# A change to a kernel

A Trainium2 kernel in Tile. Each change is traced through the code before it is run; then its result is given, and at the end why.

## The inputs

From the reference program:

~~~python
D_MODEL = 1024
BATCH = 1
SEQ = 2048
DEPTH = 1
DEC_BATCH = 8
DEC_SEQ = 8
PAST_LEN = 16384
PAGE_SIZE = 128
D_MIX = D_MODEL
D_A = D_MIX // 2
D_B = D_MIX - D_A
A_HEADS = 4
A_HEAD_DIM = D_A // A_HEADS
A_CONV = 4
A_CHUNK = 128
B_CONV = 31
N_MEM = 256
X_HEADS = 4
X_HEAD_DIM = D_MODEL // X_HEADS
D_FF = 2816
F_CONV = 3
EPS = 1e-6
IN_COLS = 2 * D_A + 2 * A_HEADS + 2 * D_B
kernel_name = "hymba_mlstm_conformer_convffn_step"
~~~

## The kernel

This version passes the check below. Parts that the changes do not touch are left out, as marked.

~~~python
# ... lines 1 to 4 stand in the diff
from concourse.masks import make_identity
from concourse._compat import with_exitstack
F32 = mybir.dt.float32
F32R = mybir.dt.float32r
I32 = mybir.dt.int32
BF16 = mybir.dt.bfloat16
AF = mybir.ActivationFunctionType
ALU = mybir.AluOpType
AX = mybir.AxisListType
PSUM = bass.MemoryType.PSUM
DRAM = bass.MemoryType.DRAM
P = 128
D = 1024
KT = D // P
L = 2048
NB, NS = 8, 8
S = NB * NS
H = 4
DA = 512
# ... lines 24 to 29 stand in the diff
FT = FF // P
EPS = 1e-6
CH = 256
NCH = L // CH
NT = L // P
# ... lines 35 to 37 left out
C_BLOCKS = [((0, 6, 0), (384, 384)), ((6, 5, 0), (384, 256)), ((11, 5, 1), (384, 320))]
@with_exitstack
def trunk_kernel(ctx: ExitStack, tc: tile.TileContext, i: dict, o: list):
    nc = tc.nc
    V, A, G, T, SY = nc.vector, nc.scalar, nc.gpsimd, nc.tensor, nc.sync
# ... lines 43 to 48 left out
    def dram(name, shape):
        return dr.tile(shape, F32, name=name, tag=name)
# ... lines 51 to 54 left out
    def act(out, in_, func, scale=1.0, bias=0.0, accum=None):
        if accum is None:
            A.activation(out, in_, func, bias=bias, scale=scale)
        else:
            A.activation(out, in_, func, bias=bias, scale=scale, accum_out=accum)
    def stt(out, in0, s, in1, op0, op1):
        V.scalar_tensor_tensor(out=out, in0=in0, scalar=s, in1=in1, op0=op0, op1=op1)
    def tt(out, a, b, op, eng=None):
        (eng or V).tensor_tensor(out=out, in0=a, in1=b, op=op)
    def ts(out, a, s1, op0, s2=None, op1=None, eng=None):
        if op1 is None:
            (eng or V).tensor_scalar(out=out, in0=a, scalar1=s1, scalar2=None, op0=op0)
        else:
            (eng or V).tensor_scalar(out=out, in0=a, scalar1=s1, scalar2=s2, op0=op0, op1=op1)
    def rsqrt(y, v, t, eng):
        ts(y.bitcast(I32), v.bitcast(I32), -0.5, ALU.mult, 1597463007.0, ALU.add, eng)
        for _ in range(3):
# ... lines 72 to 75 left out
    def transpose(out, in_):
        n = in_.shape[0]
        T.transpose(out, in_, ident[:n, :n])
    def mm(out, lhsT, rhs, start=True, stop=True):
        T.matmul(out, lhsT, rhs, start=start, stop=stop)
    def mm3(out, w, x, first, last):
        mm(out, w[0], x[0], first, False)
        mm(out, w[0], x[1], False, False)
        mm(out, w[1], x[0], False, last)
    ab = ExitStack()
    sm = ab.enter_context(tc.tile_pool(name="sm", bufs=4))
    keeps = ExitStack()
    keep = keeps.enter_context(tc.tile_pool(name="keep", bufs=1))
    cvs = ExitStack()
    cw = cvs.enter_context(tc.tile_pool(name="cw", bufs=1))
    mc = cvs.enter_context(tc.tile_pool(name="mc", bufs=1))
    phs = ExitStack()
    xtp = big = None
    def phase(name, nx, wide, narrow):
        nonlocal xtp, big
        phs.close()
        xtp = phs.enter_context(tc.tile_pool(name="x" + name, bufs=nx, reuse_waits="tile"))
# ... lines 98 to 122 stand in the diff
        raw = xtp.tile([P, D], F32, name="xt", tag="xt")
        off = 0
        for key, ap, r in parts:
            SY.dma_start(raw[off:off + r, :P], ap)
            rows[key] = (name, off)
            off += r
        pt = tps()
        transpose(pt[:, :tot], raw[:tot, :P])
        t = cst.tile([P, tot], F32, name=name)
        V.tensor_copy(t, pt[:, :tot])
# ... lines 133 to 146 left out
    def col(key, j=0):
        name, off = rows[key]
        return cols[name][:, off + j:off + j + 1]
# ... lines 150 to 153 left out
    def load_w(pool, src, width=D, bufs=None, gain=None):
        out = []
        for c in range(0, width, 512):
            raw = sm.tile([P, 512], F32, name="raw", tag="raw", bufs=2)
            SY.dma_start(raw, src[:, c:c + 512])
            w = pool.tile([P, 2, 512], F32R, name="wt", tag="wt", bufs=bufs)
            split(w[:, 0], w[:, 1], raw, gain)
            out.append(w)
        return out
    def norm_tiles(xts, junk):
        n = len(xts)
        ss = sm.tile([P, 4], F32, name="ss", tag="ss")
        if any(nt < P for _, nt in xts):
            G.memset(ss, 1.0)
        for j, (t, nt) in enumerate(xts):
            act(junk[:nt], t[:nt], AF.Square, accum=ss[:nt, j:j + 1])
        r = sm.tile([P, 4], F32, name="r", tag="r")
        tmp = sm.tile([P, 4], F32, name="tmp", tag="tmp")
        v = sm.tile([P, 4], F32, name="v", tag="v")
        ts(v[:, :n], ss[:, :n], 1.0 / D, ALU.mult, EPS, ALU.add, G)
        rsqrt(r[:, :n], v[:, :n], tmp[:, :n], G)
        return r
    def make_h(xts, gkey, dst, tps):
        r = norm_tiles(xts, dst.rearrange("p z k n -> p (z k n)")[:, :D])
        c = 0
        for j, (t, nt) in enumerate(xts):
            act(t[:nt], t[:nt], AF.Copy, scale=r[:nt, j:j + 1])
        n = sum(nt for _, nt in xts)
        kk = 1 if gkey or n > 256 else 2
        for k in range(0, KT, kk):
            pt = tps()
            for z in range(kk):
                c = z * n
                for t, nt in xts:
                    transpose(pt[:, c:c + nt], t[:nt, (k + z) * P:(k + z + 1) * P])
                    c += nt
            pv = pt[:, :kk * n].rearrange("p (k t) -> p k t", k=kk)
            split(dst[:, 0, k:k + kk, :n], dst[:, 1, k:k + kk, :n], pv, col(gkey, k) if gkey else None)
    def load_x(p_src, s_src, ch):
        out = []
        for j in range(2):
            t = xtp.tile([P, D], F32, name="xt", tag="xt")
            SY.dma_start(t, p_src(2 * ch + j))
            out.append((t, P))
        if ch == 0:
            t = xtp.tile([P, D], F32, name="xt", tag="xt")
            SY.dma_start(t[:S], s_src)
            out.append((t, S))
        return out
    def gemm_fm(pt, wts, m0, h, n):
        for k in range(KT):
            w, c = wts[k][m0 // 512], m0 % 512
            mm3(pt[:, :n], (w[:, 0, c:c + P], w[:, 1, c:c + P]),
                (h[:, 0, k, :n], h[:, 1, k, :n]), k == 0, k == KT - 1)
    def gemm_tm(pt, a, c0, nt, wts, half):
        for k in range(KT):
            mm3(pt[:nt, :], (a[:, 0, k, c0:c0 + nt], a[:, 1, k, c0:c0 + nt]),
                (wts[k][half][:, 0], wts[k][half][:, 1]),
                k == 0, k == KT - 1)
    def htile(ch):
        if ch % 2 == 0:
            return big[0].tile([P, 2, KT, CH + S], F32R, name="ha", tag="ha")
        return big[1].tile([P, 2, KT, CH], F32R, name="hb", tag="hb")
    def split(hi, lo, src, gain=None):
        if gain is None:
            A.copy(hi, src)
            tt(lo, src, f(hi), ALU.subtract)
        else:
            act(hi, src, AF.Copy, scale=gain)
            stt(lo, src, gain, f(hi), ALU.mult, ALU.subtract)
    u_d = [[dram(f"u{c}_{b}", [P, CH]) for b in range(NCH)] for c in range(H)]
    us_d = [dram(f"us{c}", [P, NB, HB + NS]) for c in range(H)]
    to_d = [dram(f"to{t}", [P, H, P if t < NT else S]) for t in range(NT + 1)]
    ax_d = [dram(f"ax{c}", [P, H, CH]) for c in range(NCH)]
# ... lines 228 to 237 stand in the diff
    ut = wa1.enter_context(tc.tile_pool(name="ut", bufs=2, side="right", reuse_waits="tile"))
    def load_in(c0):
        return [load_w(wp1, w_in[k * P:(k + 1) * P, c0:c0 + DA], DA, gain=col("g_mix", k)) for k in range(KT)]
    b8 = keep.tile([P, 2, 8], F32, name="b8")
# ... lines 242 to 244 left out
    wg = keep.tile([P, KT, 16], F32R, name="wg")
    gall = keep.tile([P, NT, 8], F32, name="gall")
    gsm = keep.tile([S, 8], F32, name="gsm")
    axs = keep.tile([P, H, NB, 3 + NS], F32, name="axs")
# ... lines 249 to 253 left out
        st = xtp.tile([P, D], F32, name="xt", tag="xt")
        SY.dma_start(st[:24, :DA], i["state_mlstm_conv"][0].rearrange("b j c -> (b j) c"))
        pt = tps()
# ... lines 257 to 261 left out
            st = xtp.tile([P, D], F32, name="xt", tag="xt")
# ... lines 263 to 266 left out
            uh = xtp.tile([P, D], F32, name="xt", tag="xt")
# ... lines 268 to 308 left out
    def gates_tm_part(ch, xts, h, n):
        gT = gTs.pop(ch)
        pt = tps()
        for j, (_, nt) in enumerate(xts):
            transpose(pt[:nt, j * 16:(j + 1) * 16], gT[:, j * P:j * P + nt])
        pv = pt[:, :32].rearrange("p (j g) -> p j g", j=2)
# ... lines 315 to 355 left out
    wqkv = mc.tile([P, 3, H, P], F32, name="wqkv")
    for j, key in enumerate(("a_wq", "a_wk", "a_wv")):
# ... lines 358 to 362 left out
    stt_t = mc.tile([P, H, P + 1], F32, name="stt_t")
# ... lines 364 to 369 left out
        act(e, ax, AF.Exp, scale=-1.0)
# ... lines 371 to 378 left out
        ts(lf, x, 0.0, ALU.min, eng=G)
# ... lines 380 to 424 left out
    def input_part(ch):
        xts = xts0 if ch == 0 else load_x(lambda t: xp[t * P:(t + 1) * P, :], xs, ch)
# ... lines 427 to 429 left out
    cur = input_part(0)
    first_loads()
    for ch in range(NCH):
# ... lines 433 to 435 left out
        for part in order:
# ... lines 437 to 440 left out
            elif ch + 1 < NCH:
                nxt = input_part(ch + 1)
        cur = nxt
    wa1.close()
    def ln_swish(cvo, nt, c0, cat):
        pt = cvlps()
# ... lines 447 to 469 left out
    def conv_taps(ot, acc, src, c, view=lambda x: x):
        side_ = cw.tile([P, CH], F32, name="cside", tag="cside", bufs=2)[:, :ot.shape[1]]
        act(view(acc), src(0), AF.Identity, scale=col("bcw", c), bias=col("bcb", c))
        act(view(side_), src(1), AF.Copy, scale=col("bcw", H + c))
        for j in range(2, 1 + CONV_G):
            pr = cw.tile([P, CH], F32, name="cprod", tag="cprod", bufs=2)[:, :ot.shape[1]]
            act(view(pr), src(j), AF.Copy, scale=col("bcw", j * H + c))
            tt(side_, side_, pr, ALU.add, G)
        for j in range(1 + CONV_G, CONV_B):
            stt(view(acc), src(j), col("bcw", j * H + c), view(acc), ALU.mult, ALU.add)
        tt(ot, side_, acc, ALU.add)
# ... lines 481 to 488 stand in the diff
                load(ue, c)
                ot = cw.tile([P, CH], F32, name="cvo", tag="cvo", bufs=6)
                conv_taps(ot[:, :nt], acc[:, z, :nt], lambda j: src(ue, j), c, view)
                cvo.append(ot)
        with tc.high_priority() if first else nullcontext():
            for j, cat in enumerate(outs):
# ... lines 495 to 504 left out
    def conv_sample():
        def bt(x):
            return x.rearrange("p (b t) -> p b t", b=NB)
        conv_all(lambda ue, c: SY.dma_start(bt(ue), us_d[c]), S, lambda ue, j: bt(ue)[:, :, j:j + NS], bt,
                 cat_d[NT:])
    conv_block(0)
# ... lines 511 to 526 stand in the diff
    def head_tail(pool, nd, nt, w, emt):
        dn = nd[:nt, :, :, P]
        hw = pool.tile([P, 6, w, 4], F32, name="hw", tag="hw")
# ... lines 530 to 532 left out
        V.reciprocal(rd, ab_)
        for j in range(w):
            for hh in range(H):
                junk = m2.tile([P, P], BF16, name="jk", tag="jk", bufs=1)
                act(junk[:nt], nd[:nt, j, hh, :P], AF.Square, accum=ss[:, j, hh:hh + 1])
# ... lines 538 to 546 left out
        pt = mlps()
        for hh in range(H):
# ... lines 549 to 553 left out
    def conv4(acc, ext, view=lambda x: x):
# ... lines 555 to 564 left out
    QKS = (0.5, 0.5 * P ** -0.5)
    def values_of(v, nt, src):
        pt = mlps()
        for hh in range(H):
# ... lines 569 to 571 left out
    def decay(dm, k, q, Mb, a, nt, capt, qi=None):
        pm = mlps()
        for hh in range(H):
            mm(pm[:nt, hh * nt:(hh + 1) * nt], Mb[:nt, hh:hh + 1].to_broadcast([nt, nt]), negi[:nt, :nt])
        for hh in range(H):
# ... lines 577 to 581 left out
        pt = mlps()
        for hh in range(H):
# ... lines 584 to 586 left out
        pt = mlps()
        for hh in range(H):
            transpose(pt[:nt, hh * P:(hh + 1) * P], k[:, hh])
        for hh in range(H):
            act(kw[:nt, hh], pt[:nt, hh * P:(hh + 1) * P], AF.Copy, scale=wdec[:, hh:hh + 1])
    def recur(nd, qi, v, dm, kw, t):
        for pr in range(2):
# ... lines 594 to 604 left out
    def sample_mlstm():
        def stile(name, w):
            return smp.tile([P, H, w], F32, name=name + "_s", tag=name)
        with tc.tile_pool(name="smp", bufs=1, reuse_waits="tile") as smp:
# ... lines 609 to 624 left out
            mcv = xtp.tile([P, D], F32, name="xt", tag="xt")
# ... lines 626 to 687 left out
            acc = stile("acc", S)
# ... lines 689 to 697 left out
            dm, kw = stile("dm", S), stile("kw", P)
# ... lines 699 to 748 left out
            nd = smp.tile([P, 1, H, P + 1], F32, name="nd_s")
            pt = mlps()
            for hh in range(H):
                transpose(pt[:S, hh * P:(hh + 1) * P], itr[:, hh, :S])
            for hh in range(H):
                act(nd[:S, 0, hh, :P], pt[:S, hh * P:(hh + 1) * P], AF.Copy, scale=exs[:, 0, hh:hh + 1])
            V.tensor_copy(nd[:S, 0, :, P], qd)
            for pr in range(2):
                pn = mlps()
                for z in range(2):
                    hh = 2 * pr + z
                    mm(pn[:S, z * 129:z * 129 + 129], dm[:S, hh, :S], v[:S, hh])
                tt(nd[:S, 0, 2 * pr:2 * pr + 2], nd[:S, 0, 2 * pr:2 * pr + 2],
# ... lines 762 to 767 stand in the diff
        raw = xw.tile([P, KT, P], F32, name="craw", tag="xt")
        SY.dma_start(raw[:, :, :nt], cat_d[t])
        ct = ctp.tile([P, 2, KT, P], F32R, name="ct", tag="ct")
        split(ct[:, 0, :, :nt], ct[:, 1, :, :nt], raw[:, :, :nt])
        xt = xw.tile([P, D], F32, name="xt", tag="xt")
        SY.dma_start(xt[:nt], xp[t * P:(t + 1) * P, :] if t < NT else xs)
        for half in range(2):
            pt = mmps()
            gemm_tm(pt, ct, 0, nt, wout, half)
            hs = slice(half * 512, half * 512 + 512)
# ... lines 778 to 783 stand in the diff
        t = m1.tile([P, H, 3 + CH], F32, name="axe", tag="axe")
        SY.dma_start(t[:, :, 3:], ax_d[ch])
        if ch == 0:
            G.memset(t[:, :, :3], 0.0)
        else:
            SY.dma_start(t[:, :, :3], ax_d[ch - 1][:, :, CH - 3:])
# ... lines 790 to 808 stand in the diff
        t, c = 2 * ch + j, slice(j * P, j * P + P)
        v = m2.tile([P, H, P + 1], F32, name="vv", tag="vv")
        values_of(v, P, lambda hh: axe[ch][:, hh, 3 + j * P:3 + j * P + P])
        dm = m2.tile([P, H, P], F32, name="dm", tag="dm")
        qi = m2.tile([P, H, P], F32, name="qi", tag="qi")
        kw = m2.tile([P, H, P], F32, name="kw", tag="kw")
        decay(dm, k[:, :, c], q[:, :, c], Mx[:, t], av[:, t], P, cap, qi)
        weighted_k(kw, k[:, :, c], P, ex[:, 1, t])
        pend[t] = (qi, v, dm, kw, t)
    nds = {}
    def recur_part(ch, j):
# ... lines 820 to 825 stand in the diff
            qkv_part(ch)
        if ch + 1 < NCH:
            conv_part(ch + 1)
        for j in range(2):
            if 0 < ch <= NCH:
                recur_part(ch - 1, j)
            if ch < NCH:
                pre_part(ch, j)
            if ch > 1:
# ... lines 835 to 843 stand in the diff
        if ch % 2 == 0 and CONV_1A + ch // 2 - 1 in range(CONV_1A, NCH):
# ... lines 845 to 856 stand in the diff
    V.tensor_copy(n4r[:4, :P], pt[:4, :P])
    SY.dma_start(n_p[0, 0], n4r[:4, :P])
    SY.dma_start(m_p[0], m0q[0:1, NT])
    pt = mlps()
    for c in range(H):
        transpose(pt[:3, c * P:(c + 1) * P], axe[NCH - 1][:, c, CH:CH + 3])
    mcv = xtp.tile([P, D], F32, name="xt", tag="xt")
    V.tensor_copy(mcv[:3, :DA], pt[:3, :])
    SY.dma_start(mconv_p[0, 0], mcv[:3, :DA])
# ... lines 866 to 1092 stand in the diff
    carry = fc.tile([P, FT, 2], F32, name="carry")
    G.memset(carry, 0.0)
    fst = fc.tile([P, FT, 2 * NB], F32, name="fst")
    fsr = i["state_ffn_conv"][0].rearrange("b j c -> (b j) c")
    for q0 in range(0, FT, 8):
# ... lines 1098 to 1104 stand in the diff
    cy_s = fc.tile([P, FT, 2 * NB], F32, name="cy_s")
    def load_fm(src):
        w = wtp.tile([P, 2, KT, P], F32R, name="wt", tag="wt")
        raw = sm.tile([P, KT, P], F32, name="raw", tag="raw", bufs=2)
        SY.dma_start(raw, src.rearrange("(k p) m -> p k m", p=P))
        split(w[:, 0], w[:, 1], raw)
# ... lines 1111 to 1120 stand in the diff
        hcs, ti = [], 0
        for n in chunks:
            hc = f2.tile([P, 2, KT, 384], F32R, name="hc", tag="hc")
            xts, c = [], 0
            while c < n:
                tid, nt = tiles[ti]
                t = f2.tile([P, D], F32, name="xt", tag="xt", bufs=3)
                SY.dma_start(t[:nt], x2_d[tid])
                xts.append((t, nt))
                c += nt
                ti += 1
            make_h(xts, "g_ffn", hc, ftp)
            hcs.append((hc, n))
        return hcs, tiles, ntile * P, smp
    nxt = block_input(C_BLOCKS[0])
    for bi in range(len(C_BLOCKS)):
        hcs, tiles, npr, smp = nxt
        ntok = npr + (S if smp else 0)
        ys = []
        for tid, nt in tiles:
# ... lines 1141 to 1144 left out
        for gsz in UP_GROUPS:
# ... lines 1146 to 1185 left out
            for fi in range(fbase, fbase + gsz):
                w = wtp.tile([P, 2, D], F32R, name="wt", tag="wt")
                raw = sm.tile([P, D], F32, name="raw", tag="raw", bufs=2)
# ... lines 1189 to 1191 left out
            if fbase + gsz == FT and bi + 1 < len(C_BLOCKS):
                nxt = block_input(C_BLOCKS[bi + 1])
            c = 0
            for (tid, nt), yt in zip(tiles, ys):
                for half in range(2):
                    pt = fps()
                    hs = slice(half * 512, half * 512 + 512)
                    for z in range(gsz):
                        mm3(pt[:nt, :], (hts[z][:, 0, c:c + nt], hts[z][:, 1, c:c + nt]),
                            (wds[z][:, 0, hs], wds[z][:, 1, hs]), z == 0, z == gsz - 1)
                    tt(yt[:nt, hs], yt[:nt, hs], pt[:nt], ALU.add)
                c += nt
            fbase += gsz
        for (tid, nt), yt in zip(tiles, ys):
            r = norm_tiles([(yt, nt)], f2.tile([P, D], BF16, name="junk", tag="junk", bufs=1))
            stt(yt[:nt], yt[:nt], r[:nt, 0:1], nf[:nt], ALU.mult, ALU.mult)
            SY.dma_start(y_prompt[0, tid * P:(tid + 1) * P, :] if tid < NT
                         else y_sample.rearrange("b t d -> (b t) d"), yt[:nt])
# ... lines 1210 to 1216 stand in the diff
            V.tensor_copy(t[:nr, :nq * P], pt[:nr, :nq * P])
            SY.dma_start(dst[:, q0 * P:(q0 + nq) * P], t[:nr, :nq * P])
def gemm_fm_k(mm3, pt, w, h, n):
    for k in range(KT):
        mm3(pt[:, :n], (w[:, 0, k], w[:, 1, k]), (h[:, 0, k, :n], h[:, 1, k, :n]), k == 0, k == KT - 1)
_INS = ['x_prompt', 'x_sample', 'mem_prompt', 'state_mlstm_C', 'state_mlstm_n', 'state_mlstm_m',
        'state_mlstm_conv', 'state_conv', 'state_ffn_conv', 'cache_mem_k', 'cache_mem_v', 'norm_mix', 'w_in',
        'a_conv_w', 'a_conv_b', 'a_wq', 'a_wk', 'a_wv', 'a_bi', 'a_bf', 'a_hnorm', 'b_conv_w', 'b_conv_b',
        'b_ln_g', 'b_ln_b', 'w_out', 'norm_x', 'norm_mem', 'x_wq', 'x_wk', 'x_wv', 'x_wo', 'norm_ffn', 'f_wup',
        'f_conv_w', 'f_conv_b', 'f_wdown', 'norm_final']
_OUTS = [(1, L, D), (NB, NS, D),
# ... lines 1228 to 1246 left out
~~~

## The check

Each version is built for the chip and then run in the instruction-level simulator with its race detector on. The run must end, and the outputs must be finite and agree with the reference within bounds. A version can fail by a data race, a semaphore race, a deadlock, NaN or inf, wrong values, a read of memory that it has not written, or a refusal by the build. The simulator fills memory that was never written with NaN and refuses most reads of bytes that still belong to an earlier tile. Tile gives a tile its slot at its first write; tiles of one tag take their slots in the order in which the code first writes them, while other ready work may be reordered; a deadlock over slots is found when the kernel is built. The race detector takes semaphore waits and drains, with what follows from them, as order. Queue order serves between TensorE's matmuls and transposes, except in the row-tile case below; on another engine it does not order a compute instruction's write after an earlier compute instruction's read, whatever the distance. It also counts as data races, when nothing orders them, two engines on one PSUM bank and 32-partition quadrant, reads included; two matmuls from different row tiles of one tiling mode into one bank and quadrant; and two Pool instructions in which different Q7 cores both read or both write the same 16 partitions, the cores being counted from each operand's start partition. A wait on an engine's compute instruction covers its earlier compute instructions. Most reads of SBUF or PSUM bytes last written under another tensor's name are refused, padding included.

## Change 1, to the kernel above

~~~diff
--- before.py
+++ after.py
@@ -1,4 +1,5 @@
 from contextlib import ExitStack, nullcontext
+from itertools import cycle
 import concourse.bass as bass
 import concourse.tile as tile
 from concourse import mybir
@@ -24,6 +25,8 @@
 CONV_A, CONV_B, CONV_F = 4, 31, 3
 CONV_G = 8
 CONV_1A = 6
+FOLD_STEPS = 4
+PS_BANKS = {"A": 3, "B": 1, "C": 1, "D": 2, "E": 1}
 HB = CONV_B - 1
 M = 256
 FF = 2816
@@ -98,25 +101,14 @@
         if wide or narrow:
             big = [phs.enter_context(tc.tile_pool(name=f"h{name}{z}", bufs=1, reuse_waits="tile")) for z in "ab"]
     phase("1", 3, 1, 1)
-    pscs = ExitStack()
-    psc = pscs.enter_context(tc.tile_pool(name="psc", bufs=1, space=PSUM))
-    cv_tags = {"cvl": ("cvl", 1), "cva": ("cva", 2)}
-    pss = ExitStack()
-    psn = {}
-    ps = None
-    def psum(name, **bufs):
-        nonlocal ps
-        pss.close()
-        ps = pss.enter_context(tc.tile_pool(name=name, bufs=2, space=PSUM, reuse_waits="tile"))
-        psn.clear()
-        psn.update(bufs)
-    psum("ps1", mm=3, tp=2)
-    def bank(tag):
-        return lambda: ps.tile([P, 512], F32, name=tag, tag=tag, bufs=psn[tag])
-    mmps, tps, mlps, mrps, ndps, kvps = [bank(t) for t in ("mm", "tp", "ml", "mr", "nd", "kv")]
-    def cvlps():
-        tag, n = cv_tags["cvl"]
-        return psc.tile([P, 512], F32, name="cvl", tag=tag, bufs=n)
+    ps = ctx.enter_context(tc.tile_pool(name="ps", bufs=1, space=PSUM))
+    def banks(*tags):
+        turn = cycle(tags)
+        def get():
+            tag = next(turn)
+            return ps.tile([P, 512], F32, name="ps" + tag, tag=tag, bufs=PS_BANKS[tag])
+        return get
+    mmps, tps, cvlps, cvaps = banks("A"), banks("B", "C"), banks("E"), banks("D")
     rows = {}
     def vec_cols(name, parts):
         tot = sum(r for _, _, r in parts)
@@ -228,10 +220,8 @@
     cat_d = [dram(f"cat{t}", [P, KT, P if t < NT else S]) for t in range(NT + 1)]
     x1_d = [dram(f"x1_{t}", [P if t < NT else S, D]) for t in range(NT + 1)]
     x2_d = [dram(f"x2_{t}", [P if t < NT else S, D]) for t in range(NT + 1)]
-    q_d = [dram(f"q{c}", [P, KT, CH]) for c in range(NCH)]
-    qs_d = dram("qs", [P, KT, S])
-    mk_d = [dram(f"mk{t}", [P, D]) for t in range(2)]
-    mv_d = [dram(f"mv{t}", [P, D]) for t in range(2)]
+    wf_d = [dram(f"wf{k}", [P, D]) for k in range(KT)]
+    mo_d = [dram(f"mo{k}", [P, D]) for k in range(KT)]
     w_in = i["w_in"][0]
     wa1 = ExitStack()
     wp1 = wa1.enter_context(tc.tile_pool(name="wp1", bufs=32, side="right", reuse_waits="tile"))
@@ -481,8 +471,7 @@
     def conv_all(load, nt, src, view, outs, first=True):
         cvo = []
         for pr in range(2):
-            tag, n = cv_tags["cva"]
-            acc = psc.tile([P, 2, CH], F32, name="cva", tag=tag, bufs=n)
+            acc = cvaps().rearrange("p (z t) -> p z t", z=2)
             for z in range(2):
                 c = 2 * pr + z
                 ue = cw.tile([P, NB * (HB + NS)], F32, name="ue", tag="ue", bufs=2)
@@ -511,16 +500,11 @@
     conv_sample()
     for b in range(1, CONV_1A):
         conv_block(b)
-    pss.close()
-    pscs.close()
-    psc = pscs.enter_context(tc.tile_pool(name="psc2", bufs=1, space=PSUM, reuse_waits="tile"))
-    cv_tags = {"cvl": ("cv", 1), "cva": ("cv", 1)}
-    psum("ps2", ml=3, nd=1, mr=1, mm=2)
     phs.close()
-    wos = ExitStack()
-    wpo = wos.enter_context(tc.tile_pool(name="wpo", bufs=16, side="right", reuse_waits="tile"))
-    xtp = xw = wos.enter_context(tc.tile_pool(name="xw", bufs=4, side="right", reuse_waits="tile"))
-    ctp = wos.enter_context(tc.tile_pool(name="ctp", bufs=2, side="right", reuse_waits="tile"))
+    mlps, ndps, mrps, mmps, cvlps = banks("A"), banks("B"), banks("C"), banks("D"), banks("E")
+    cvaps = cvlps
+    xws = ExitStack()
+    xtp = xw = xws.enter_context(tc.tile_pool(name="xw", bufs=6, side="right", reuse_waits="tile"))
     ml = ExitStack()
     m1 = ml.enter_context(tc.tile_pool(name="m1", bufs=2, reuse_waits="tile"))
     m2 = ml.enter_context(tc.tile_pool(name="m2", bufs=2, reuse_waits="tile"))
@@ -762,6 +746,85 @@
                    pn[:S, :258].rearrange("p (z e) -> p z e", z=2), ALU.add)
             head_tail(smp, nd, S, 1, exs[:, 1:2])
             head_out(nd[:, 0], S, to_d[NT], cat_d[NT])
+    def fold_memory():
+        with tc.tile_pool(name="kva", bufs=1, side="right", reuse_waits="tile") as kva, \
+                tc.tile_pool(name="kvb", bufs=1, side="right", reuse_waits="tile") as kvb:
+            def rowt():
+                return kvb.tile([P, D], F32, name="row", tag="row", bufs=3)
+            def pairt():
+                return kvb.tile([P, 2, D], F32R, name="pair", tag="pair", bufs=2)
+            xts = []
+            for j in range(2):
+                t = xtp.tile([P, D], F32, name="xt", tag="xt")
+                SY.dma_start(t, i["mem_prompt"][0, j * P:(j + 1) * P, :])
+                xts.append((t, P))
+            hm = kva.tile([P, 2, KT, M], F32R, name="hm")
+            make_h(xts, None, hm, mmps)
+            for key, out in (("x_wk", memk_p), ("x_wv", memv_p)):
+                mT = kvb.tile([P, 2, KT, M], F32R, name="mT", tag="mT")
+                for half in range(2):
+                    hs = slice(half * 512, half * 512 + 512)
+                    yield
+                    pts = [mmps() for _ in range(2)]
+                    for k in range(KT):
+                        w = load_w(kva, i[key][0][k * P:(k + 1) * P, hs], 512, 3, gain=col("g_mem", k))[0]
+                        for j in range(2):
+                            c = slice(j * P, j * P + P)
+                            mm3(pts[j], (hm[:, 0, k, c], hm[:, 1, k, c]), (w[:, 0], w[:, 1]), k == 0, k == KT - 1)
+                    for j in range(2):
+                        t = rowt()
+                        V.tensor_copy(t[:, :512], pts[j])
+                        SY.dma_start(out[0, 0, j * P:(j + 1) * P].rearrange("m h d -> m (h d)")[:, hs], t[:, :512])
+                        pt = mmps()
+                        for k in range(4):
+                            transpose(pt[:, k * P:(k + 1) * P], t[:, k * P:(k + 1) * P])
+                        ks, js = slice(4 * half, 4 * half + 4), slice(j * P, j * P + P)
+                        split(mT[:, 0, ks, js], mT[:, 1, ks, js], pt.rearrange("p (k m) -> p k m", k=4))
+                if key == "x_wk":
+                    for r in range(KT):
+                        yield
+                        raw = rowt()
+                        SY.dma_start(raw, i["x_wq"][0][r * P:(r + 1) * P, :])
+                        wT = pairt()
+                        for half in range(2):
+                            pt = mmps()
+                            hs = slice(half * 512, half * 512 + 512)
+                            for k in range(4):
+                                transpose(pt[:, k * P:(k + 1) * P], raw[:, half * 512 + k * P:half * 512 + (k + 1) * P])
+                            split(wT[:, 0, hs], wT[:, 1, hs], pt)
+                        wf = rowt()
+                        for half in range(2):
+                            pt = mmps()
+                            for z in range(2):
+                                for kt in range(2):
+                                    k = 4 * half + 2 * z + kt
+                                    c = slice(k * P, k * P + P)
+                                    mm3(pt[:, z * M:(z + 1) * M], (wT[:, 0, c], wT[:, 1, c]),
+                                        (mT[:, 0, k], mT[:, 1, k]), kt == 0, kt == 1)
+                            act(wf[:, half * 512:half * 512 + 512], pt, AF.Copy, scale=col("g_x", r))
+                        SY.dma_start(wf_d[r], wf)
+                else:
+                    for hh in range(H):
+                        yield
+                        ws = []
+                        for kt in range(2):
+                            raw = rowt()
+                            k = 2 * hh + kt
+                            SY.dma_start(raw, i["x_wo"][0][k * P:(k + 1) * P, :])
+                            w = pairt()
+                            split(w[:, 0], w[:, 1], raw)
+                            ws.append(w)
+                        for mt in range(2):
+                            mo = rowt()
+                            for half in range(2):
+                                pt = mmps()
+                                hs = slice(half * 512, half * 512 + 512)
+                                for kt in range(2):
+                                    c = slice(mt * P, mt * P + P)
+                                    mm3(pt, (mT[:, 0, 2 * hh + kt, c], mT[:, 1, 2 * hh + kt, c]),
+                                        (ws[kt][:, 0, hs], ws[kt][:, 1, hs]), kt == 0, kt == 1)
+                                A.copy(mo[:, hs], pt)
+                            SY.dma_start(mo_d[2 * hh + mt], mo)
     wout = None
     def out_part(t):
         nt = P if t < NT else S
@@ -778,6 +841,7 @@
             tt(xt[:nt, hs], xt[:nt, hs], pt[:nt], ALU.add)
         SY.dma_start(x1_d[t], xt[:nt])
     side = sample_mlstm()
+    fold = fold_memory()
     axe = {}
     st_ = {}
     def conv_part(ch):
@@ -790,19 +854,31 @@
         axe[ch] = t
         acc = m1.tile([P, H, CH], F32, name="acc", tag="acc")
         conv4(acc, lambda c, j: t[:, c, j:j + CH])
-        st_[ch] = [acc]
+        st_[ch] = acc
     def qkv_part(ch):
-        acc, = st_[ch]
-        qk = []
+        acc = st_[ch]
+        t = m2.tile([P, H, CH], F32, name="qk", tag="qk")
+        for pr in range(2):
+            pt = mlps()
+            for z in range(2):
+                mm(pt[:, z * CH:(z + 1) * CH], wqk[:, 2 * pr + z], acc[:, 2 * pr + z])
+            act(t[:, 2 * pr:2 * pr + 2], pt.rearrange("p (h t) -> p h t", h=2), AF.Copy, scale=QKS[0] * QKS[1])
+        st_[ch] = t, acc
+    wqk = m1.tile([P, H, P], F32, name="wqk", bufs=1)
+    def fold_qk():
+        wT = []
         for j in range(2):
-            t = m2.tile([P, H, CH], F32, name="qk", tag=f"qk{j}")
-            for pr in range(2):
-                pt = mlps()
-                for z in range(2):
-                    mm(pt[:, z * CH:(z + 1) * CH], wqkv[:, j, 2 * pr + z], acc[:, 2 * pr + z])
-                act(t[:, 2 * pr:2 * pr + 2], pt.rearrange("p (h t) -> p h t", h=2), AF.Copy, scale=QKS[j])
-            qk.append(t)
-        st_[ch] = qk
+            pt = mlps()
+            for hh in range(H):
+                transpose(pt[:, hh * P:(hh + 1) * P], wqkv[:, j, hh])
+            t = m2.tile([P, 512], F32, name="wT", tag=("dm", "qi")[j])
+            V.tensor_copy(t, pt)
+            wT.append(t)
+        pt = mlps()
+        for hh in range(H):
+            c = slice(hh * P, hh * P + P)
+            mm(pt[:, c], wT[0][:, c], wT[1][:, c])
+        V.tensor_copy(wqk, pt.rearrange("p (h e) -> p h e", h=H))
     pend = {}
     def pre_part(ch, j):
         q, k = st_[ch]
@@ -820,6 +896,7 @@
         if j == 0:
             nds[ch] = m2.tile([P, 2, H, P + 1], F32, name="nd", tag="nd")
         recur(nds[ch][:, j], *pend.pop(2 * ch + j))
+    fold_qk()
     conv_part(0)
     for ch in range(NCH + 2):
         if ch < NCH:
@@ -835,9 +912,16 @@
                 head_out(nds[ch - 2][:, j], P, to_d[2 * ch - 4 + j], cat_d[2 * ch - 4 + j])
             for _ in range(2):
                 next(side, None)
+            for _ in range(FOLD_STEPS):
+                next(fold, None)
             if ch > 2:
                 out_part(2 * ch - 6 + j)
-        if ch == 0:
+        if ch == 1:
+            for _ in fold:
+                pass
+            wos = ExitStack()
+            wpo = wos.enter_context(tc.tile_pool(name="wpo", bufs=16, side="right", reuse_waits="tile"))
+            ctp = wos.enter_context(tc.tile_pool(name="ctp", bufs=2, side="right", reuse_waits="tile"))
             wout = [load_w(wpo, i["w_out"][0][k * P:(k + 1) * P, :]) for k in range(KT)]
         if 0 < ch <= NCH:
             head_tail(m2, nds[ch - 1], P, 2, ex[:, 0, 2 * ch - 2:2 * ch])
@@ -845,12 +929,15 @@
             conv_block(CONV_1A + ch // 2 - 1)
     pt = mlps()
     for hh in range(H):
-        transpose(pt[:, hh * P:(hh + 1) * P], stt_t[:, hh, :P])
+        mm(pt[:, hh * P:(hh + 1) * P], stt_t[:, hh, :P], wqkv[:, 1, hh])
     ha = m2.tile([P, H, P], F32, name="ha", tag="to")
-    V.tensor_copy(ha, pt.rearrange("p (h t) -> p h t", h=H))
+    ts(ha, pt.rearrange("p (h t) -> p h t", h=H), QKS[1], ALU.mult)
     SY.dma_start(C_p[0, 0].rearrange("h v k -> v h k"), ha)
+    pt = mlps()
+    for hh in range(H):
+        mm(pt[:, hh:hh + 1], wqkv[:, 1, hh], stt_t[:, hh, P:])
     n4 = m2.tile([P, 4], F32, name="n4", tag="n4")
-    V.tensor_copy(n4, stt_t[:, :, P])
+    ts(n4, pt[:, :4], QKS[1], ALU.mult)
     pt = mlps()
     transpose(pt[:4, :P], n4)
     n4r = xtp.tile([P, D], F32, name="xt", tag="xt")
@@ -866,227 +953,183 @@
     ml.close()
     cvs.close()
     keeps.close()
-    s3 = ExitStack()
-    wpq = s3.enter_context(tc.tile_pool(name="wpq", bufs=16, reuse_waits="tile"))
-    wq = [load_w(wpq, i["x_wq"][0][k * P:(k + 1) * P, :], gain=col("g_x", k)) for k in range(KT)]
-    pss.close()
-    pscs.close()
-    psum("ps3", mm=4, tp=4)
-    phase("3", 4, 1, 1)
-    at = phs.enter_context(tc.tile_pool(name="at3", bufs=2, reuse_waits="tile"))
-    def query_in(ch):
-        h = htile(ch)
-        make_h(load_x(lambda t: x1_d[t], x1_d[NT], ch), None, h, tps)
-        return ch, h
-    def query_part(ch, h):
-        n = CH + (S if ch == 0 else 0)
-        for m in range(KT):
+    at1 = ExitStack()
+    hp = at1.enter_context(tc.tile_pool(name="hp", bufs=2, reuse_waits="tile"))
+    wfp = at1.enter_context(tc.tile_pool(name="wfp", bufs=16, reuse_waits="tile"))
+    scps, tps, smps = banks("A"), banks("B", "C"), banks("E")
+    SC = M ** -0.5
+    def rows_in(t):
+        nt = P if t < NT else S
+        xt = xtp.tile([P, D], F32, name="xt", tag="xt")
+        SY.dma_start(xt[:nt], x1_d[t])
+        h = hp.tile([P, 2, KT, P], F32R, name="h", tag="h")
+        r = norm_tiles([(xt, nt)], h.rearrange("p z k n -> p (z k n)")[:, :D])
+        for k in range(0, KT, 4):
+            pt = tps()
+            for z in range(4):
+                transpose(pt[:, z * nt:(z + 1) * nt], xt[:nt, (k + z) * P:(k + z + 1) * P])
+            split(h[:, 0, k:k + 4, :nt], h[:, 1, k:k + 4, :nt],
+                  pt[:, :4 * nt].rearrange("p (k t) -> p k t", k=4))
+        ts(r[:nt, 1:2], r[:nt, 0:1], SC, ALU.mult, eng=G)
+        ts(r[:nt, 2:3], r[:nt, 0:1], -SC, ALU.mult, eng=G)
+        return xt, h, r
+    def softmax(pt, p, nt, scale, nscale):
+        pv = pt[:nt, :2 * M].rearrange("p (w m) -> p w m", w=2)
+        s4 = sm.tile([P, 4, 2], F32, name="s4", tag="s4")
+        V.reduce_max(s4[:nt, 0], pv, axis=AX.X)
+        ts(s4[:nt, 1], s4[:nt, 0], nscale, ALU.mult)
+        for j in range(2):
+            act(p[:nt, j], pv[:, j], AF.Exp, scale=scale, bias=s4[:nt, 1, j:j + 1], accum=s4[:nt, 2, j:j + 1])
+        V.reciprocal(s4[:nt, 3], s4[:nt, 2])
+        for j in range(2):
+            ts(p[:nt, j], p[:nt, j], s4[:nt, 3, j:j + 1], ALU.mult)
+    ins_ = {}
+    probs = {}
+    def scores(t, half):
+        _, h, r = ins_[t]
+        pt = scps()
+        gemm_tm(pt, h, 0, P, wf, half)
+        p = pp.tile([P, 2, M], F32, name="p", tag="p")
+        softmax(pt, p, P, r[:, 1:2], r[:, 2:3])
+        probs[t, half] = p
+    pTs = {}
+    def probs_t(t):
+        pTs[t] = pT = op.tile([P, 2, KT, P], F32R, name="pT", tag="pT")
+        for half in range(2):
+            p = probs.pop((t, half))
+            pt = tps()
+            for z in range(4):
+                transpose(pt[:, z * P:(z + 1) * P], p[:, z // 2, z % 2 * P:(z % 2 + 1) * P])
+            ks = slice(4 * half, 4 * half + 4)
+            split(pT[:, 0, ks], pT[:, 1, ks], pt.rearrange("p (k t) -> p k t", k=4))
+    def out_rows(t):
+        xt = ins_.pop(t)[0]
+        pT = pTs.pop(t)
+        for half in range(2):
             pt = mmps()
-            gemm_fm(pt, wq, m * P, h, n)
-            qt = at.tile([P, CH + S], F32, name="qt", tag="qt", bufs=2)
-            A.copy(qt[:, :n], pt[:, :n])
-            SY.dma_start(q_d[ch][:, m, :], qt[:, :CH])
-            if ch == 0:
-                SY.dma_start(qs_d[:, m, :], qt[:, CH:])
-    def memory_kv():
-        with tc.tile_pool(name="hmp", bufs=1, side="right", reuse_waits="tile") as hmp:
-            xts = []
+            gemm_tm(pt, pT, 0, P, mo, half)
+            hs = slice(half * 512, half * 512 + 512)
+            tt(xt[:, hs], xt[:, hs], pt, ALU.add)
+        SY.dma_start(x2_d[t], xt)
+    def sample_attention():
+        xt, h, r = rows_in(NT)
+        qt = xtp.tile([P, D], F32, name="xt", tag="xt")
+        pts = [mmps() for _ in range(2)]
+        for k in range(KT):
+            w = load_w(pp, i["x_wq"][0][k * P:(k + 1) * P, :], bufs=3, gain=col("g_x", k))
+            for half in range(2):
+                mm3(pts[half][:S], (h[:, 0, k, :S], h[:, 1, k, :S]), (w[half][:, 0], w[half][:, 1]),
+                    k == 0, k == KT - 1)
+        for half in range(2):
+            act(qt[:S, half * 512:half * 512 + 512], pts[half][:S], AF.Copy, scale=r[:S, 0:1])
+        qs = pp.tile([P, KT, S], F32, name="qs")
+        pt = tps()
+        for k in range(KT):
+            transpose(pt[:, k * S:(k + 1) * S], qt[:S, k * P:(k + 1) * P])
+        V.tensor_copy(qs, pt.rearrange("p (k t) -> p k t", k=KT))
+        sco = pp.tile([P, H, 2, S], F32, name="sco", tag="sco")
+        for b in range(NB):
+            yield
+            kts = []
             for j in range(2):
                 t = xtp.tile([P, D], F32, name="xt", tag="xt")
-                SY.dma_start(t, i["mem_prompt"][0, j * P:(j + 1) * P, :])
-                xts.append((t, P))
-            hm = hmp.tile([P, 2, KT, M], F32R, name="hm")
-            make_h(xts, None, hm, tps)
-            for key, out, scr in (("x_wk", memk_p, mk_d), ("x_wv", memv_p, mv_d)):
-                for half in range(2):
-                    hs = slice(half * 512, half * 512 + 512)
-                    yield
-                    pts = [mmps() for _ in range(2)]
-                    for k in range(KT):
-                        w = load_w(hmp, i[key][0][k * P:(k + 1) * P, hs], 512, 3, gain=col("g_mem", k))[0]
-                        for j in range(2):
-                            c = slice(j * P, j * P + P)
-                            mm3(pts[j], (hm[:, 0, k, c], hm[:, 1, k, c]), (w[:, 0], w[:, 1]), k == 0, k == KT - 1)
+                SY.dma_start(t, i["cache_mem_k"][0, b, j * P:(j + 1) * P].rearrange("m h d -> m (h d)"))
+                kts.append(t)
+            kT = [pp.tile([P, 4, M], F32, name="kT", tag="wt", bufs=3) for _ in range(2)]
+            for k2 in range(KT // 2):
+                pt = tps()
+                for z in range(2):
                     for j in range(2):
-                        t = hmp.tile([P, 512], F32, name="kvo", tag="kvo", bufs=1)
-                        V.tensor_copy(t, pts[j])
-                        SY.dma_start(out[0, 0, j * P:(j + 1) * P].rearrange("m h d -> m (h d)")[:, hs], t)
-                        SY.dma_start(scr[j][:, hs], t)
-    side = memory_kv()
-    out_part(NT)
-    cur = query_in(0)
-    for t in range(2 * NCH - 2, NT):
-        out_part(t)
-    wos.close()
-    s4 = ExitStack()
-    wp4 = s4.enter_context(tc.tile_pool(name="wp4", bufs=16, side="right", reuse_waits="tile"))
-    for ch in range(NCH):
-        nxt = query_in(ch + 1) if ch + 1 < NCH else None
-        query_part(*cur)
-        next(side, None)
-        cur = nxt
-    phs.close()
-    s3.close()
-    psum("ps4", mm=2, tp=2, ml=1)
-    phase("4", 4, 0, 0)
-    at = s4.enter_context(tc.tile_pool(name="at4", bufs=2, reuse_waits="tile"))
-    qs = at.tile([P, KT, S], F32, name="qs", bufs=1)
-    SY.dma_start(qs, qs_d)
-    mkT = [at.tile([P, 2, 4, M], F32R, name="mkT", tag="mkT") for _ in range(2)]
-    mks = []
-    for j in range(2):
-        t = xtp.tile([P, D], F32, name="xt", tag="xt")
-        SY.dma_start(t, mk_d[j])
-        mks.append(t)
-    for k in range(KT):
-        pt = tps()
-        for j in range(2):
-            transpose(pt[:, j * P:(j + 1) * P], mks[j][:, k * P:(k + 1) * P])
-        split(mkT[k // 4][:, 0, k % 4], mkT[k // 4][:, 1, k % 4], pt[:, :M])
-    mvt = [load_w(at, mv_d[j], bufs=4) for j in range(2)]
-    wts = [load_w(wp4, i["x_wo"][0][k * P:(k + 1) * P, :]) for k in range(KT)]
-    SC = M ** -0.5
-    def softmax(pt, p, nt, w):
-        pv = pt[:nt, :w * M].rearrange("p (w m) -> p w m", w=w)
-        s4 = sm.tile([P, 4, 2], F32, name="s4", tag="s4")
-        V.reduce_max(s4[:nt, 0, :w], pv, axis=AX.X)
-        ts(s4[:nt, 1, :w], s4[:nt, 0, :w], -SC, ALU.mult)
-        for j in range(w):
-            act(p[:nt, j], pv[:, j], AF.Exp, scale=SC, bias=s4[:nt, 1, j:j + 1], accum=s4[:nt, 2, j:j + 1])
-        V.reciprocal(s4[:nt, 3, :w], s4[:nt, 2, :w])
-        for j in range(w):
-            ts(p[:nt, j], p[:nt, j], s4[:nt, 3, j:j + 1], ALU.mult)
-    def out_proj(ox, c0, nt, t):
-        xt = xtp.tile([P, D], F32, name="xt", tag="xt")
-        SY.dma_start(xt[:nt], x1_d[t])
-        for half in range(2):
-            pt = mmps()
-            gemm_tm(pt, ox, c0, nt, wts, half)
-            hs = slice(half * 512, half * 512 + 512)
-            tt(xt[:nt, hs], xt[:nt, hs], pt[:nt], ALU.add)
-        SY.dma_start(x2_d[t], xt[:nt])
-    qfs = {}
-    def scores(ch, hh):
-        if hh % 2 == 0:
-            qf = at.tile([P, 4, CH], F32, name="qf", tag="qf")
-            SY.dma_start(qf, q_d[ch][:, 2 * hh:2 * hh + 4])
-            qfs[ch, hh // 2] = qf
-        qh = at.tile([P, 2, 2, CH], F32R, name="qh", tag="qh")
-        split(qh[:, 0], qh[:, 1], qfs[ch, hh // 2][:, 2 * (hh % 2):2 * (hh % 2) + 2])
-        pt = ps.tile([P, 512], F32, name="sc", tag="sc", bufs=2)
-        mk = mkT[hh // 2]
-        for j in range(2):
-            for kt in range(2):
-                kk = (2 * hh + kt) % 4
-                mm3(pt[:, j * M:(j + 1) * M], (qh[:, 0, kt, j * P:(j + 1) * P], qh[:, 1, kt, j * P:(j + 1) * P]),
-                    (mk[:, 0, kk], mk[:, 1, kk]), kt == 0, kt == 1)
-        p = at.tile([P, 2, M], F32, name="p", tag="p")
-        softmax(pt, p, P, 2)
-        return p
-    def values(ox, hh, p):
-        pt = tps()
-        for mt in range(2):
-            for j in range(2):
-                transpose(pt[:, mt * CH + j * P:mt * CH + (j + 1) * P], p[:, j, mt * P:(mt + 1) * P])
-        pT = at.tile([P, 2, 2, CH], F32R, name="pT", tag="pT")
-        split(pT[:, 0], pT[:, 1], pt.rearrange("p (m t) -> p m t", m=2))
-        pt = mlps()
-        for dt in range(2):
-            d0 = (hh % 2) * 256 + dt * P
-            for mt in range(2):
-                w = mvt[mt][hh // 2]
-                mm3(pt[:, dt * CH:(dt + 1) * CH], (w[:, 0, d0:d0 + P], w[:, 1, d0:d0 + P]),
-                    (pT[:, 0, mt], pT[:, 1, mt]), mt == 0, mt == 1)
-        split(ox[:, 0, 2 * hh:2 * hh + 2, :CH], ox[:, 1, 2 * hh:2 * hh + 2, :CH],
-              pt.rearrange("p (d t) -> p d t", d=2))
-    sco = at.tile([P, H, 2, S], F32, name="sco", tag="sco", bufs=1)
-    def sample_keys(b):
-        kts = []
-        for j in range(2):
-            t = xtp.tile([P, D], F32, name="xt", tag="xt")
-            SY.dma_start(t, i["cache_mem_k"][0, b, j * P:(j + 1) * P].rearrange("m h d -> m (h d)"))
-            kts.append(t)
-        kT = [at.tile([P, 4, M], F32, name="kT", tag="kT") for _ in range(2)]
-        for k2 in range(KT // 2):
-            pt = tps()
-            for z in range(2):
-                for j in range(2):
-                    transpose(pt[:, z * M + j * P:z * M + (j + 1) * P],
-                              kts[j][:, (2 * k2 + z) * P:(2 * k2 + z + 1) * P])
-            A.copy(kT[k2 // 2][:, 2 * (k2 % 2):2 * (k2 % 2) + 2], pt.rearrange("p (z m) -> p z m", z=2))
-        pt = mlps()
-        for hh in range(H):
-            for mt in range(2):
-                c0 = (hh * 2 + mt) * NS
-                for kt in range(2):
-                    mm(pt[:, c0:c0 + NS], kT[hh // 2][:, 2 * (hh % 2) + kt, mt * P:(mt + 1) * P],
-                       qs[:, 2 * hh + kt, b * NS:(b + 1) * NS], kt == 0, kt == 1)
-        V.tensor_copy(sco[:, :, :, b * NS:(b + 1) * NS],
-                      pt[:, :64].rearrange("p (h m t) -> p h m t", h=H, m=2))
-    prs = at.tile([P, H * 2, S], F32, name="prs", bufs=1)
-    oxs = []
-    def sample_probs():
+                        transpose(pt[:, z * M + j * P:z * M + (j + 1) * P],
+                                  kts[j][:, (2 * k2 + z) * P:(2 * k2 + z + 1) * P])
+                A.copy(kT[k2 // 2][:, 2 * (k2 % 2):2 * (k2 % 2) + 2], pt.rearrange("p (z m) -> p z m", z=2))
+            pt = smps()
+            for hh in range(H):
+                for mt in range(2):
+                    c0 = (hh * 2 + mt) * NS
+                    for kt in range(2):
+                        mm(pt[:, c0:c0 + NS], kT[hh // 2][:, 2 * (hh % 2) + kt, mt * P:(mt + 1) * P],
+                           qs[:, 2 * hh + kt, b * NS:(b + 1) * NS], kt == 0, kt == 1)
+            V.tensor_copy(sco[:, :, :, b * NS:(b + 1) * NS],
+                          pt[:, :64].rearrange("p (h m t) -> p h m t", h=H, m=2))
+        yield
+        prs = pp.tile([P, H * 2, S], F32, name="prs")
         for pr in range(2):
             pt = tps()
             for z in range(2):
                 for mt in range(2):
                     transpose(pt[:S, z * M + mt * P:z * M + (mt + 1) * P], sco[:, 2 * pr + z, mt])
-            p = at.tile([P, 2, M], F32, name="p", tag="p")
-            softmax(pt, p, S, 2)
+            p = pp.tile([P, 2, M], F32, name="p", tag="p")
+            softmax(pt, p, S, SC, -SC)
             pt = tps()
             for z in range(2):
                 for mt in range(2):
                     transpose(pt[:, (z * 2 + mt) * S:(z * 2 + mt + 1) * S], p[:S, z, mt * P:(mt + 1) * P])
             V.tensor_copy(prs[:, 4 * pr:4 * pr + 4], pt[:, :4 * S].rearrange("p (z t) -> p z t", z=4))
-    def sample_values(b):
-        vts = []
-        for j in range(2):
-            t = xtp.tile([P, D], F32, name="xt", tag="xt")
-            SY.dma_start(t, i["cache_mem_v"][0, b, j * P:(j + 1) * P].rearrange("m h d -> m (h d)"))
-            vts.append(t)
-        pt = mlps()
-        for dt in range(KT):
-            hh = dt // 2
-            for mt in range(2):
-                mm(pt[:, dt * NS:(dt + 1) * NS], vts[mt][:, dt * P:(dt + 1) * P],
-                   prs[:, 2 * hh + mt, b * NS:(b + 1) * NS], mt == 0, mt == 1)
-        if not oxs:
-            oxs.append(at.tile([P, KT, S], F32, name="oxs", tag="sco", bufs=1))
-        V.tensor_copy(oxs[0][:, :, b * NS:(b + 1) * NS], pt[:, :64].rearrange("p (d t) -> p d t", d=KT))
-    def sample_step(n):
-        if n < NB:
-            sample_keys(n)
-        elif n == NB:
-            sample_probs()
-        elif n <= 2 * NB:
-            sample_values(n - NB - 1)
-    units = [(ch, hh) for ch in range(NCH) for hh in range(H)]
-    oxt = {}
-    probs = {units[0]: scores(*units[0])}
-    for n, (ch, hh) in enumerate(units):
-        if n + 1 < len(units):
-            probs[units[n + 1]] = scores(*units[n + 1])
-        if hh == 0:
-            oxt[ch] = at.tile([P, 2, KT, CH], F32R, name="ox", tag="ox")
-        values(oxt[ch], hh, probs.pop((ch, hh)))
-        if n % 2:
-            sample_step(n // 2)
-        if ch and hh % 2 == 0:
-            out_proj(oxt[ch - 1], (hh // 2) * P, P, 2 * ch - 2 + hh // 2)
-    sample_step(2 * NB)
-    for j in range(2):
-        out_proj(oxt[NCH - 1], j * P, P, NT - 2 + j)
-    ox = at.tile([P, 2, KT, CH], F32R, name="ox", tag="ox")
-    split(ox[:, 0, :, :S], ox[:, 1, :, :S], oxs[0])
-    out_proj(ox, 0, S, NT)
-    s4.close()
-    phs.close()
-    pss.close()
+        oxs = pp.tile([P, KT, S], F32, name="oxs", tag="sco")
+        for b in range(NB):
+            yield
+            vts = []
+            for j in range(2):
+                t = xtp.tile([P, D], F32, name="xt", tag="xt")
+                SY.dma_start(t, i["cache_mem_v"][0, b, j * P:(j + 1) * P].rearrange("m h d -> m (h d)"))
+                vts.append(t)
+            pt = smps()
+            for dt in range(KT):
+                hh = dt // 2
+                for mt in range(2):
+                    mm(pt[:, dt * NS:(dt + 1) * NS], vts[mt][:, dt * P:(dt + 1) * P],
+                       prs[:, 2 * hh + mt, b * NS:(b + 1) * NS], mt == 0, mt == 1)
+            V.tensor_copy(oxs[:, :, b * NS:(b + 1) * NS], pt[:, :64].rearrange("p (d t) -> p d t", d=KT))
+        yield
+        ox = pp.tile([P, 2, KT, S], F32R, name="ox")
+        split(ox[:, 0], ox[:, 1], oxs)
+        xt = xtp.tile([P, D], F32, name="xt", tag="xt")
+        SY.dma_start(xt[:S], x1_d[NT])
+        pts = [mmps() for _ in range(2)]
+        for k in range(KT):
+            w = load_w(pp, i["x_wo"][0][k * P:(k + 1) * P, :], bufs=3)
+            for half in range(2):
+                mm3(pts[half][:S], (ox[:, 0, k], ox[:, 1, k]), (w[half][:, 0], w[half][:, 1]),
+                    k == 0, k == KT - 1)
+        for half in range(2):
+            hs = slice(half * 512, half * 512 + 512)
+            tt(xt[:S, hs], xt[:S, hs], pts[half][:S], ALU.add)
+        SY.dma_start(x2_d[NT], xt[:S])
+    wf = [load_w(wfp, wf_d[k]) for k in range(KT)]
+    out_part(NT)
+    for t in range(2 * NCH - 2, NT):
+        out_part(t)
+    ins_[0] = rows_in(0)
+    wos.close()
+    at2 = ExitStack()
+    pp = at2.enter_context(tc.tile_pool(name="pp", bufs=1, side="right", reuse_waits="tile"))
+    op = at2.enter_context(tc.tile_pool(name="op", bufs=2, side="right", reuse_waits="tile"))
+    mop = at2.enter_context(tc.tile_pool(name="mop", bufs=16, side="right", reuse_waits="tile"))
+    for half in range(2):
+        scores(0, half)
+    mo = [load_w(mop, mo_d[k]) for k in range(KT)]
+    side = sample_attention()
+    for t in range(NT):
+        if t + 1 < NT:
+            ins_[t + 1] = rows_in(t + 1)
+            scores(t + 1, 0)
+        probs_t(t)
+        if t + 1 < NT:
+            scores(t + 1, 1)
+        for _ in range(1 + t % 2):
+            next(side, None)
+        out_rows(t)
+    for _ in side:
+        pass
+    at1.close()
+    at2.close()
+    xws.close()
     ab.close()
     fc = ctx.enter_context(tc.tile_pool(name="fc", bufs=1, reuse_waits="tile"))
     f2 = ctx.enter_context(tc.tile_pool(name="f2", bufs=2, reuse_waits="tile"))
     wtp = ctx.enter_context(tc.tile_pool(name="wtf", bufs=7, reuse_waits="tile"))
-    psf = ctx.enter_context(tc.tile_pool(name="psf", bufs=2, space=PSUM, reuse_waits="tile"))
+    ftp, fps = banks("B", "C"), banks("A", "A", "A", "D", "D", "E")
     sm = ctx.enter_context(tc.tile_pool(name="smf", bufs=4, reuse_waits="tile"))
     nf = fc.tile([P, D], F32, name="nf")
     SY.dma_start(nf, i["norm_final"].partition_broadcast(P))
@@ -1098,7 +1141,7 @@
         nq = min(8, FT - q0)
         t = f2.tile([P, D], F32, name="xt", tag="xt", bufs=3)
         SY.dma_start(t[:16, :nq * P], fsr[:, q0 * P:(q0 + nq) * P])
-        pt = psf.tile([P, 512], F32, name="tp", tag="tp")
+        pt = ftp()
         for q_ in range(nq):
             transpose(pt[:, q_ * 16:(q_ + 1) * 16], t[:16, q_ * P:(q_ + 1) * P])
         V.tensor_copy(fst[:, q0:q0 + nq], pt[:, :nq * 16].rearrange("p (q j) -> p q j", q=nq))
@@ -1111,10 +1154,6 @@
         return w
     wup = i["f_wup"][0]
     wdn = i["f_wdown"][0]
-    def ftp():
-        return psf.tile([P, 512], F32, name="tp", tag="tp", bufs=2)
-    def fps():
-        return psf.tile([P, 512], F32, name="fm", tag="fm", bufs=6)
     def block_input(blk):
         (t0, ntile, smp), chunks = blk
         tiles = [(t0 + j, P) for j in range(ntile)] + ([(NT, S)] if smp else [])
@@ -1210,7 +1249,7 @@
     for src, dst, nr in ((carry, fconv_p[0, 0], 2), (cy_s, fconv_s[0].rearrange("b j c -> (b j) c"), 2 * NB)):
         for q0 in range(0, FT, 4):
             nq = min(4, FT - q0)
-            pt = psf.tile([P, 512], F32, name="tp", tag="tp")
+            pt = ftp()
             for q_ in range(nq):
                 transpose(pt[:nr, q_ * P:(q_ + 1) * P], src[:, q0 + q_])
             t = f2.tile([P, 512], F32, name="fo", tag="y")
~~~

### Trace

1. The hunks, in order.
 - Import of `cycle`; constants `FOLD_STEPS`, `PS_BANKS`.
 - DRAM: `q_d, qs_d, mk_d, mv_d` go; `wf_d, mo_d` come.
 - `conv_all` takes its accumulator from `cvaps()`.
 - mLSTM set-up: getters are rebound, `xw` grows from 4 to 6 buffers, `wpo` and `ctp` open later.
 - New `fold_memory`, pools `kva`, `kvb` on the right side.
 - `qkv_part` and `fold_qk` fold the q and k weights; the final C and n are multiplied by `wqkv[:, 1]`.
 - Loop: `fold` is stepped, `wos` opens at ch 1.
 - Attention is rewritten with pools `hp`, `wfp` (left) and `pp`, `op`, `mop` (right).
 - FFN: PSUM getters are replaced.

2. PSUM banks. `PS_BANKS` sums to 3+1+1+2+1 = 8, each tile `[P, 512]` F32 = 2 KiB, one bank. The Trainium skill's PSUM page gives 8 banks per partition. All fit, and no second PSUM pool remains. In the first phase A=3, B and C alternate, D=2, E=1, which are the former mm, tp, cva and cvl counts. In the mLSTM phase A=3, B=1, C=1, D=2, E=1 match ml, nd, mr, mm and cv. The unused `kvps` had no entry in any `psum(...)` call, so no caller is lost.

3. Does `fold_memory` starve on tag D? `pts` takes both D slots. At j=0 `V.tensor_copy(t[:, :512], pts[0])` frees one, and `pt = mmps()` takes it; j=1 goes alike. No yield stands between taking `pts` and reading them. That question closes on the copy before each request.

4. Pool stack on the right during the fold. Yields: keys 2, x_wq rows 8, values 2, heads 4, in all 16. Trips: ch 0 gives 2×4 = 8 steps, ch 1 another 8, then `for _ in fold: pass` finishes and closes `kvb`, `kva`. Only then do `wpo` and `ctp` open, above `xw`. The first `out_part` comes at ch 3. Last in, first out holds.

5. Folded q and k. `mm` gives lhsT.T @ rhs. `wT[0]` is Wq transposed, `wT[1]` is Wk transposed, so `wqk` = Wq Wkᵀ, and `t` = Wk Wqᵀ acc, scaled by `QKS[0] * QKS[1]`. With k replaced by `acc`, k·q keeps its value. The state then holds acc in place of k: C = stt_tᵀ Wk times `QKS[1]`, and n = Wkᵀ stt_t[:, :, P] times `QKS[1]`. Both are what the final lines compute. `acc` has two buffers: acc(ch+2) is written after both `pre_part(ch, j)`. Closed.

6. Memory folds. Row r of `wf_d`: lhsT `wT[:, c]` is [head dim, row], rhs `mT[:, k]` is [head dim, m]; the column is half*512+z*M+m, head 2*half+z, with k = 4*half+2*z+kt. `scores` reads `wf[k][half]` as two heads of M columns; indices agree. `mo_d[2*hh+mt]` is [m, D], and `probs_t` puts head 2*half+z//2, block z%2 at 4*half+z = 2*head+mt. These agree too. `wf_d` and `mo_d` are fully written, 8 tiles each, before `load_w` reads them.

7. `xw` slots in attention. xt(t) is held from `rows_in(t)` to the store in `out_rows(t)`, so at most xt(t) and xt(t+1) are held; each sample step needs 2 more, and the first needs 2 (`xt`, `qt`). 4 of 6 suffice when slots come from the free ones, and the held tiles' release does not depend on the sample's loads. No cycle appears.

8. SBUF space in the mLSTM phase. Right side before: 64+16+16 = 96 KiB. Now during the fold: `xw` 24, `kva` 16+12 = 28, `kvb` 12+16+16 = 44, total 96. Left: `qk` shrinks by 8 KiB, `wqk` adds 2. After the fold the right side is 24+64+16 = 104, a net growth of 2 KiB against before. The left total lies partly in left-out lines, so this cannot be formed.

9. SBUF space in attention, in bytes per partition. Every pool listed here is printed.
 Right side:
 - `xw`: 6 × 1024 × 4 = 24,576. It closes only at `xws.close()` after the loop.
 - `pp`: `wt` 3 × 2×512×4 = 12,288; `p` 2,048; `qs` 8×64×4 = 2,048; `sco` (shared by `oxs`) 2,048; `prs` 2,048; `ox` 2×8×64×4 = 4,096. Total 24,576.
 - `op`: 2 × 2×8×128×4 = 16,384.
 - `mop`: 16 × 4,096 = 65,536.
 Sum 131,072.
 Left side:
 - `hp`: 2 × 8,192 = 16,384.
 - `wfp`: 16 × 4,096 = 65,536.
 Sum 81,920.
 Both sides together: 212,992 bytes = 208 KiB exactly.

10. What else is open then? `sm` belongs to `ab`, closed only by `ab.close()` after the loop. It carries `raw` with `bufs=2` of [P, 512] F32, 4,096 bytes, and the small `ss, r, tmp, v, s4` tiles in four buffers. The identity used by `transpose` adds 512 bytes in a pool never closed here, with the column tiles. So demand is at least 212,992 + 4,096 + 512 = 217,600 bytes, 212.5 KiB.

11. The limit. The Trainium skill's SBUF page gives 224 KiB active per partition on trn2, less 16 KiB of DMA-descriptor scratch, about 208 KiB usable, that is 212,992 bytes. Demand passes it by at least 4,608 bytes. Could some pool be closed already? `ml`, `cvs`, `keeps` and `wos` are closed and were not counted. `at1` and `at2` both close after the loop, and `wf` and `mo` are both read in it, so all are live together. Could tags merge? `kT` already shares `wt`, `oxs` shares `sco`; both were counted once. The excess stands, unless the allocator has more than the stated usable size.

12. The earlier point `rows_in(0)` with `wos` still open: left 80, right 24+64+16 = 104, in all 184 KiB plus `sm`; it fits. The overrun starts with the `at2` pools.

13. FFN getters: `ftp` on B and C gives 2, `fps` cycles A, A, A, D, D, E, which gives 6, as before. No fault there.

14. Weighing. Algebra, banks, slots and pool order hold on the printed lines. The attention pools together exceed the usable SBUF on every schedule, and that is met when pools are placed, before any run. The forecast is a refusal for lack of space; the doubt is how much the builder really keeps back.

Verdict before the run: the build refuses it (chance of passing: 27 in 100).

### Result

The version deadlocked.

~~~text
DeadlockException: Deadlock detected!
Tile wt_15300 (needed by I-15301, InstTensorCopy from kernel.py::211) is waiting for a slot of tag 'wt' (without tag= or offset=, a tile's tag is its name) of pool 'pp' (bufs=3); all of that tag's slots are held by wt_15279, wt_15284, wt_15295.
Tile raw_15314 (needed by I-15315, InstDMACopy from kernel.py::150) is waiting for a slot of tag 'raw' (without tag= or offset=, a tile's tag is its name) of pool 'sm' (bufs=2); all of that tag's slots are held by raw_15298, raw_15309.
Tile psC_14029 (needed by I-14030, InstMatmult from kernel.py::81) is waiting for a slot of tag 'C' of pool 'ps' (bufs=1); all of that tag's slots are held by psC_14009.
Tile p_13999 (needed by I-14003, InstActivation from kernel.py::62) is waiting for a slot of tag 'p' (without tag= or offset=, a tile's tag is its name) of pool 'pp' (bufs=1); all of that tag's slots are held by p_13950.
Tile xt_14321 (needed by I-14322, InstDMACopy from kernel.py::964) is waiting for a slot of tag 'xt' (without tag= or offset=, a tile's tag is its name) of pool 'xw' (bufs=6); all of that tag's slots are held by xt_13887, xt_14103, xt_14224, xt_14226, xt_14246, xt_14248.
If the tiles on a line above must be live at the same time, raise bufs= for their tag or give some of them another tag.
  line 1282, in kernel: with _tile.TileContext(nc, schedule_with_timeline_sim=True) as tc:
~~~

## Trying a fix

By spacing, `p_13950` and `p_13999` are the two halves of `scores(7, ...)`; `psC_14009` is the first `pt` of the sample softmax in trip t = 6. That softmax's `p` also has tag `p` (`bufs=1`), so it queues behind `p_13999`, which waits for `p_13950`. Only `probs_t(7)` in the next trip reads `p_13950`, through later B and C tiles. The sample's second `pt`, tag B, comes first and needs the sample's `p`. That closes the circle; the `xt`, `wt` and `raw` lines follow from it, since `prs` never comes. Change 1 set it off with that shared tag. A repair must take the sample's `p` out of this queue. Tag `ox`, larger and unused until the end, costs no space; more buffers for `p` would.

~~~diff
--- before.py
+++ after.py
@@ -1060,5 +1060,5 @@
                 for mt in range(2):
                     transpose(pt[:S, z * M + mt * P:z * M + (mt + 1) * P], sco[:, 2 * pr + z, mt])
-            p = pp.tile([P, 2, M], F32, name="p", tag="p")
+            p = pp.tile([P, 2, M], F32, name="p", tag="ox")
             softmax(pt, p, S, SC, -SC)
             pt = tps()
~~~

The sample's two `p` tiles now follow only each other, and `ox` is written after both are read, so `psC_14009` drains and `prs` is made. The prompt's `p` tiles still take turns, each released by `probs_t` without the sample's softmax in the way. The slot is 4,096 bytes for `ox` against 2,048 for `p`, so `pp` does not grow. The risk is a later fault in the feed-forward part or in values, which the deadlock kept from being reached. Chance of passing: 72 in 100.

The patched version passed the check.

The run confirms that taking the sample's `p` out of the queue of tag `p` removes the deadlock; the patched version was not run on a chip. It cures the fault, in unchanged space, and gives up no part of the change. One link of the cause is wrong: `p_13950` is not read "through later B and C tiles". The half-0 transposes of `probs_t(7)` take a C bank alone, behind the sample's second C bank. B serves half 1, so the order on B closes a second circle, through `p_13999`: half 1 stands behind the sample's second `pt`, whose first write reads the sample's `p`.

Two more phrases of the try go too far. "Must" is too strict, since three slots for `p` would by the same rule break both circles; that was not run. Nor is `probs_t` "without the sample's softmax in the way": `probs_t(7)` still follows the sample's B and C tiles, which now drain without a slot of tag `p`.

## Why change 1 failed

The deciding rule is the stated one: a slot comes at first write, in code order within a tag. In the circle through `p_13950` it acts on tag `p` and on tag C. By the turns of `tps`, the sample's four requests take C, B, C, B, `rows_in(8)` takes C and B, and half 0 of `probs_t(7)` takes C. That C bank stands behind the sample's second C request, which waits for the first C bank. The first is held until the Exp of `softmax(pt, p, S, SC, -SC)` has read it, and that Exp needs the sample's `p`.

Before the change the prompt and the sample already shared tag `p`, which came from `at4` with two buffers. `values` popped one prompt tile before `sample_step`, so one was outstanding and a slot was left for the sample. The change keeps both halves of a row tile across the step, with one slot.

On a chip. The build stops while the instructions are being ordered, so no program exists and nothing reaches a chip.

The trace in hindsight. Step 7 tested only the `xw` slots and wrote "No cycle appears". Its clause that the held tiles' release "does not depend on the sample's loads" is false: `probs_t` takes its B and C banks behind the sample's earlier key transposes, which read those loads. Step 9 listed "`p` 2,048" as a size and never asked how many `p` tiles live at once. `probs[t, half] = p`, the pop in `probs_t`, and the sample's `p = pp.tile([P, 2, M], F32, name="p", tag="p")` between them show it. Following `tps` through t = 6 shows the sample holding a bank while it waits for a `p` that only a later `tps` request can free. Step 14's "Algebra, banks, slots and pool order hold on the printed lines" is therefore false for the slots.

Steps 11, 12 ("The overrun starts with the `at2` pools") and 14 took the page's "about 208 KiB usable" as the limit, with a doubt left open in 11 and 14. The patched version keeps every size in that list, at least 217,600 bytes, and is built. So a refusal for lack of space does not follow: the builder accepted more than the page's approximate figure of 212,992 bytes.

To carry over. When a change interleaves two users of one tag, count the tiles live between first write and last read, then follow the other slots each holds while it waits, such as a PSUM bank that the releasing code must take later.
